# A change to a kernel

A Trainium2 kernel in raw Bass. Each change is traced through the code before it is run; then its result is given, and at the end why.

## The inputs

From the reference program:

~~~python
D_MODEL = 2048
BATCH = 1
SEQ = 256
DEPTH = 1
DEC_BATCH = 8
DEC_SEQ = 4
PAST_LEN = 2048
PAGE_SIZE = 128
N_HEADS = 16
N_KV_HEADS = 4
HEAD_DIM = 64
Q_GROUP = N_HEADS // N_KV_HEADS
ATTN_WIDTH = N_HEADS * HEAD_DIM
KV_WIDTH = N_KV_HEADS * HEAD_DIM
WINDOW = 128
ATTN_BLOCK = 128
ROPE_THETA = 10000.0
POOL_WINDOWS = (2, 4, 8, 16)
N_POOL_GROUPS = 4
POOL_WIDTH = D_MODEL // 2
POOL_GROUP = POOL_WIDTH // N_POOL_GROUPS
POOL_OUT_GROUP = D_MODEL // N_POOL_GROUPS
POOL_HIST = max(POOL_WINDOWS) - 1
IN_WIDTH = ATTN_WIDTH + 2 * KV_WIDTH + POOL_WIDTH + 2 * D_MODEL
PEER_HEADS = 8
N_KEYS = 128
N_EXPERTS = N_KEYS * N_KEYS
D_KEY = 256
HALF_KEY = D_KEY // 2
PEER_TOPK = 16
PEER_CHUNK = 128
ALPHA = (2.0 * DEPTH) ** 0.25
BETA = (8.0 * DEPTH) ** -0.25
LN_EPS = 1e-5
NEG_INF = -1e30
kernel_name = 'hybrid_pool_swa_peer_decode_step'
_drawn_inputs = setup_inputs
def setup_inputs(seed: int = 0) -> dict:
    key = jax.random.key(seed)
    ks = jax.random.split(key, 24)
    f32 = jnp.float32
    buf = min(WINDOW, PAST_LEN)
    nrm = lambda k, shape, scale: jax.random.normal(k, shape, f32) * scale
    return {
        'x_prompt': nrm(ks[0], (BATCH, SEQ, D_MODEL), 1.0),
        'x_sample': nrm(ks[1], (DEC_BATCH, DEC_SEQ, D_MODEL), 1.0),
        'cache_k': nrm(ks[2], (DEC_BATCH, buf, N_KV_HEADS, HEAD_DIM), 1.0),
        'cache_v': nrm(ks[3], (DEC_BATCH, buf, N_KV_HEADS, HEAD_DIM), 1.0),
        'state_pool': nrm(ks[4], (DEC_BATCH, POOL_HIST, POOL_WIDTH), 1.0),
        'w_in': nrm(ks[5], (D_MODEL, IN_WIDTH), D_MODEL ** -0.5),
        'b_in': nrm(ks[6], (IN_WIDTH,), 0.02),
        'attn_sinks': nrm(ks[7], (N_HEADS,), 0.5),
        'w_attn_br': nrm(ks[8], (ATTN_WIDTH, D_MODEL), ATTN_WIDTH ** -0.5),
        'w_pool': nrm(ks[9], (N_POOL_GROUPS, POOL_GROUP, POOL_OUT_GROUP), POOL_GROUP ** -0.5),
        'pool_scale': 1.0 + nrm(ks[10], (N_POOL_GROUPS, POOL_OUT_GROUP), 0.1),
        'w_out': nrm(ks[11], (D_MODEL, D_MODEL), BETA * D_MODEL ** -0.5),
        'ln1_g': 1.0 + nrm(ks[12], (D_MODEL,), 0.02),
        'ln1_b': nrm(ks[13], (D_MODEL,), 0.02),
        'w_query': nrm(ks[14], (D_MODEL, PEER_HEADS * D_KEY), D_MODEL ** -0.5),
        'sub_keys': nrm(ks[15], (PEER_HEADS, 2, N_KEYS, HALF_KEY), HALF_KEY ** -0.5),
        'peer_u': nrm(ks[16], (N_EXPERTS, D_MODEL), D_MODEL ** -0.5),
        'peer_v': nrm(ks[17], (N_EXPERTS, D_MODEL), BETA),
        'ln2_g': 1.0 + nrm(ks[18], (D_MODEL,), 0.02),
        'ln2_b': nrm(ks[19], (D_MODEL,), 0.02),
    }
def setup_inputs(seed=0):
    import zlib
    import numpy as np
    out = dict(_drawn_inputs(seed))
    spreads = {}
    factors = {'b_in': 2.763, 'attn_sinks': 8.0, 'ln2_g': 2.841, 'ln2_b': 2.912}
    for name, (base, spread) in spreads.items():
        noise = np.random.default_rng([zlib.crc32(name.encode()), seed]).standard_normal(out[name].shape)
        drawn = base * np.exp(spread * noise) if base else spread * noise
        out[name] = __import__('jax').numpy.asarray(drawn.astype(out[name].dtype))
    for name, factor in factors.items():
        out[name] = (out[name] * factor).astype(out[name].dtype)
    return out
~~~

## The kernel

This version passes the check below. Parts that the changes do not touch are left out, as marked.

~~~python
from contextlib import ExitStack
import numpy as np
import concourse.bass as bass
from concourse import mybir
F32 = mybir.dt.float32
F32R = mybir.dt.float32r
U32 = mybir.dt.uint32
ALU = mybir.AluOpType
ACT = mybir.ActivationFunctionType
AX_X = mybir.AxisListType.X
P = 128
D = 2048
# ... lines 13 to 15 left out
T = SEQ + NS
# ... lines 17 to 25 left out
ALPHA = 2.0 ** 0.25
EPS = 1e-5
NEG = -1e30
SCALE = HD ** -0.5
KT = D // P
# ... lines 31 to 34 left out
PHASES = {"u": (8, 1), "kv": (4, 1), "q": (8, 1), "gates": (32, 1), "pool": (2, 8), "attn": (8, 2),
          "out": (16, 1), "query": (16, 1), "peer_u": (128, 1), "peer_v": (128, 2)}
UNIT0, OUT0 = {}, {}
_u = _o = 0
for _name, (_n, _k) in PHASES.items():
    UNIT0[_name], OUT0[_name] = _u, _o
# ... lines 41 to 56 stand in the diff
ROT = (0, 1, 3, 4)
KEY_BANK = (2, 5)
TW = T + 8
CONST = {}
_c = 0
for _name, _n in (("ident", 128), ("cos", T), ("sin", T), ("mask", 2 * WIN), ("smask", WIN + NS),
# ... lines 63 to 68 left out
for _name, _n in (("b_in", 52), ("scale", 16), ("sink", 16), ("ssink", 4), ("g1", 16), ("b1", 16),
# ... lines 70 to 96 left out
class Tally:
    def __init__(self, sem):
        self.sem, self.base, self.k = sem, 0, 0
    def inc(self, instruction):
        instruction.then_inc(self.sem, 1)
        self.k += 1
        return self.base + self.k
# ... lines 104 to 109 left out
def layer(nc, xT, w_in, w_pool, w_attn, w_out, w_query, keysT, peer_u, peer_v, vecs, consts,
# ... lines 111 to 113 left out
    with ctx:
        def sb(name, shape, dt=F32):
            return ctx.enter_context(nc.sbuf_tensor(name, shape, dt))
        def sem(name):
            return ctx.enter_context(nc.semaphore(name))
# ... lines 119 to 123 left out
        R = sb("R", [P, KT, T])
        ah = sb("a_hi", [P, KT, T], F32R)
        al = sb("a_lo", [P, KT, T], F32R)
        vec = sb("vec", [P, VECS])
        cst = sb("cst", [P, CONSTS])
        ones = sb("ones", [P, P])
        tiny = sb("tiny", [P, 2])
# ... lines 131 to 152 left out
        GG, o_front = carve(0, 32, T)
# ... lines 154 to 186 left out
        SQ = GG[:, 26:28, :]
        SUMF, SQF, FIRST, VAR, RS0 = (GG[:, n, :] for n in (22, 23, 24, 25, 28))
# ... lines 189 to 205 left out
        MEAN, o = carve(o, T)
# ... lines 207 to 211 left out
        GS, o_ab = carve(o_ab, TOKS, P)
        ps = ctx.enter_context(nc.psum_tensor("ps", [P, 8, 512], F32))
        SB4 = ps[:, 2:6, :]
        TB = ps[:, 6, :]
        OB = ps[:, 7, :]
# ... lines 217 to 222 stand in the diff
            return cst[:, CONST[name][0]:CONST[name][1]]
        def V(name):
            return vec[:, VEC[name][0]:VEC[name][1]]
        loaded = [sem(f"half_loaded_{n}") for n in range(4)]
        hi_ready, lo_ready = sem("hi_ready"), sem("lo_ready")
        outs_done = sem("outs_done")
        ev_act, ev_dve = sem("evicted_by_act"), sem("evicted_by_dve")
# ... lines 230 to 248 left out
        ln_pe, ln_dve, n_aff, n_hi, n_lo = (sem(n) for n in (
            "ln_pe", "ln_dve", "ln_scaled", "h_hi", "h_lo"))
        n_full, y_affine = sem("h_ready"), sem("y_affine_by_dve")
        ln_mean, ln_pcentred = sem("ln_mean"), sem("ln_centred_by_pool")
        ln_centred, ln_var, ln_sqrt, y_normed = (sem(n) for n in (
            "ln_centred", "ln_variance", "ln_sqrt", "y_normed"))
        shifted, squared, sq_added = sem("r_shifted"), sem("r_squared"), sem("square_added")
# ... lines 256 to 270 left out
        def bc(ap, axis, n):
            a = ap.unsqueeze(axis)
            shape = list(a.shape)
            shape[axis] = n
            return a.broadcast_to(shape)
        def block_piece(sp, b, s, n, i=None):
# ... lines 277 to 282 left out
            if n == 0 and i is not None:
                sp.wait_ge(act_ready, 8 * (2 * i + s + 1))
                for m in range(2):
                    sp.wait_ge(a_stored[m], 16 * (2 * i + s + 3) + 1)
            sp.dma_start(dst, src).then_inc(blk_in[s], 16)
        def gate_bank(j, t):
            return ps[:, 2 + 2 * (j % 2) + t // 2, 256 * (t % 2):256 * (t % 2) + 256].rearrange(
                "p (s e) -> p s e", s=2)
        def own_rows(t, odd):
            return t[64 * odd:64 * odd + 64, 8:16, SEQ:T].rearrange("p (a n) t -> p a n t", a=2)
        def own_cols(odd):
            return OB[64 * odd:64 * odd + 64, :].rearrange("p (a g n t) -> p a g n t", a=2, g=2, n=QG)[:, :, odd]
# ... lines 295 to 312 stand in the diff
            def add_square(e):
                ve.wait_ge(squared, KT * n + e + 1)
# ... lines 315 to 322 stand in the diff
            def low(e):
                if n == 0:
                    ve.wait_ge(gr_hi, e + 1)
                    ve.scalar_tensor_tensor(out=bl[:, e, 0:T], in0=R[:, e, :], scalar=V("g1")[:, e:e + 1],
                                            in1=bh[:, e, 0:T].bitcast(F32), op0=ALU.mult, op1=ALU.subtract)\
                        .then_inc(gr_lo, 1)
# ... lines 329 to 335 stand in the diff
            ve.tensor_tensor(FIRST, R[:, 0, :], R[:, 1, :], ALU.add).then_inc(ln_dve, 1)
            for e in range(2, 4):
                take(e)
            ve.wait_ge(ln_pe, 3 * n + 1)
# ... lines 340 to 384 stand in the diff
                else:
                    ve.wait_ge(ln_centred, own_tiles.index(e) + 1)
                ve.tensor_tensor(R[:, e, :], R[:, e, :], RSTD, ALU.mult).then_inc(n_aff, 1)
                if e - 2 >= AFFINE:
                    affine(e - 2)
            for e in range(KT - 2, KT):
                affine(e)
        def norm_pool(pool):
            pool.wait_ge(ln_mean, 2)
# ... lines 394 to 409 stand in the diff
                out = HO[c][r, P * (g // 2):P * (g // 2) + P]
                for kb, pr in enumerate(probs):
                    last = pe.matmul(out, VN[:, kb, g * HD:g * HD + HD], pr[:, g, :],
                                     start=(kb == 0), stop=(kb == len(probs) - 1))
            return last
        @block.sync
        def _(sp):
            def load(src, u0, i, j):
                for h in range(2):
                    sp.wait_ge(lo_ready, 2 * (u0 + j) + h - 3 + i * 4)
                    sp.dma_start(raw[:, j % 2, h * HU:h * HU + HU], src[:, h * HU:h * HU + HU])\
                        .then_inc(loaded[2 * (j % 2) + h], 16)
            def stream(src, u0, n, first=0):
                with sp.Fori(0, n // 2) as i:
                    for j in range(2):
                        load(src[first + 2 * i + j], u0, i, j)
            for q in range(PIECES):
                x, s = slice(2 * q, 2 * q + 2), slice(W8 * q, W8 * q + W8)
                sp.dma_start(R[:, x, :], xT[:, x, :]).then_inc(x_loaded[q], 16)
                for u in range(FIRST_UNITS):
                    sp.dma_start(first_w(u, raw, RAW2)[:, s], w_in[u, :, s]).then_inc(w_loaded[q][u], 16)
            sp.dma_start(vec[:, :], vecs).then_inc(vec_in, 16)
            for u in (4, 5):
                for h in range(2):
                    sp.wait_ge(w0_lo, FIRST_UNITS * (4 * h + 3) + u - 3)
                    sp.dma_start(raw[:, u % 2, h * HU:h * HU + HU], w_in[u, :, h * HU:h * HU + HU])\
                        .then_inc(loaded[2 * (u % 2) + h], 16)
            sp.dma_start(cst[:, :], consts).then_inc(consts_in, 16)
            sp.dma_start(SIN, stT).then_inc(state_in, 16)
            stream(w_in, 6, 18, first=6)
            sp.wait_ge(d_split, PG)
            sp.wait_ge(u_stored, 32)
            sp.wait_ge(q_rope, 2)
            sp.dma_start(KC, kcT).then_inc(caches_in, 16)
            sp.dma_start(VC, vc).then_inc(caches_in, 16)
# ... lines 445 to 448 left out
            sp.wait_ge(h_pv, 2 * QG)
            sp.wait_ge(kv_stored, 32)
            sp.dma_start(R[:, :, :], xT).then_inc(x_again, 16)
            stream(w_out, UNIT0["out"], 8)
            sp.wait_ge(ev_dve, DVE_EV0["attn"] + KT)
            sp.dma_start(SK, keysT).then_inc(keys_in, 16)
            stream(w_out, UNIT0["out"] + 8, 8, first=8)
            stream(w_query, UNIT0["query"], 16)
            stream(peer_u, UNIT0["peer_u"], (BLOCKS - 1) * 8)
            sp.wait_ge(g_stored, 64 * WITH + 65)
            for n in range(2):
                sp.wait_ge(a_stored[n], 33)
            for j in range(8):
                load(peer_u[(BLOCKS - 1) * 8 + j], UNIT0["peer_u"] + (BLOCKS - 1) * 8, 0, j)
                block_piece(sp, j // 4, j // 4, j % 4)
            with sp.Fori(0, BLOCKS // 2 - 1) as i:
                for s in range(2):
                    for j in range(8):
                        load(peer_v[16 * i + 8 * s + j], UNIT0["peer_v"] + 8 * s, 8 * i, j)
                        if j < 4:
                            block_piece(sp, 2 * i + s + 2, s, j, i)
# ... lines 470 to 477 stand in the diff
        @block.gpsimd
        def _(pool):
            def lower_half(j, h, mark):
                pool.wait_ge(hi_ready, mark)
                s = slice(h * HU, h * HU + HU)
                pool.tensor_tensor(wl[:, j, s], raw[:, j, s], wh[:, j, s].bitcast(F32),
                                   ALU.subtract).then_inc(lo_ready, 1)
# ... lines 485 to 494 left out
        def _(act):
            def hi(phase, i, j):
                units, per = PHASES[phase]
                act.wait_ge(outs_done, OUT0[phase] + (i + j) * per + 1)
                k = (j + 1) % 2
                for h in range(2):
                    act.wait_ge(loaded[2 * k + h], 16 * ((UNIT0[phase] - FIRST_UNITS) // 2 + (j + 1) // 2 + 1) + i * 8)
                    s = slice(h * HU, h * HU + HU)
                    act.activation(wh[:, k, s], raw[:, k, s], ACT.Copy).then_inc(hi_ready, 1)
            def wait_out(phase, n):
                act.wait_ge(outs_done, OUT0[phase] + n + 2)
            def units(phase, n, first, body, step=2):
                with act.Fori(0, n // step) as i:
                    for j in range(step):
                        hi(phase, first + step * i, j)
                        body(first + step * i, j)
# ... lines 511 to 513 left out
            for q in range(PIECES):
                x, s = slice(2 * q, 2 * q + 2), slice(W8 * q, W8 * q + W8)
                act.wait_ge(x_loaded[q], 16)
                act.activation(ah[:, x, :], R[:, x, :], ACT.Copy).then_inc(x_hi, 1)
# ... lines 518 to 524 left out
            def ev_u(i, j, bank=None):
                bank = j if bank is None else bank
                wait_out("u", i + j)
                bias = V("b_in")[:, bass.ds(i + j, 1)]
                act.activation(UP[:, bass.ds(i + j, 1), 16:16 + SEQ], ps[:, bank:bank + 1, 0:SEQ], ACT.Identity,
                               bias=bias)
                act.activation(US[:, bass.ds(i + j, 1), :, 16:20].rearrange("p a b s -> p (a b) s"),
                               ps[:, bank, SEQ:T].rearrange("p (b s) -> p b s", b=DB),
                               ACT.Identity, bias=bias).then_inc(ev_act, 1)
            act.wait_ge(outs_done, 2)
            for h in range(2):
                act.wait_ge(loaded[h], 16)
                s = slice(h * HU, h * HU + HU)
                act.activation(wh[:, 0, s], raw[:, 0, s], ACT.Copy).then_inc(hi_ready, 1)
# ... lines 539 to 541 left out
            act.activation(bh[:, :, T:T + 1], V("g1").unsqueeze(2), ACT.Copy).then_inc(gb_hi, 1)
            act.activation(bh[:, :, T + 1:T + 2], V("b1").unsqueeze(2), ACT.Copy).then_inc(gb_hi, 1)
            act.wait_ge(ev_act, 8)
            act.activation(HOUT.rearrange("p (a s) -> p a s", a=8), UP[:, :, 16 + SEQ - HIST:], ACT.Copy)\
                .then_inc(u_rows, 1)
            act.activation(UOUT.rearrange("p (a s) -> p a s", a=8 * DB),
                           US[:, :, :, 16:20].rearrange("p a b s -> p (a b) s"), ACT.Copy).then_inc(u_rows, 1)
            act.wait_ge(x_lo, 8)
            def ev_kv(i, j):
                wait_out("kv", i + j)
                act.activation(R[:, bass.ds(8 + i + j, 1), :], ps[:, j:j + 1, 0:T], ACT.Identity,
                               bias=V("b_in")[:, bass.ds(8 + i + j, 1)]).then_inc(ev_act, 1)
            def ev_q(i, j):
                wait_out("q", i + j)
                act.activation(R[:, bass.ds(i + j, 1), :], ps[:, j:j + 1, 0:T], ACT.Identity,
                               bias=V("b_in")[:, bass.ds(12 + i + j, 1)]).then_inc(ev_act, 1)
            def ev_gate(i, j):
                wait_out("gates", i + j)
                act.activation(GG[:, bass.ds(i + j, 1), :], ps[:, j % 2:j % 2 + 1, 0:T], ACT.Sigmoid,
                               bias=V("b_in")[:, bass.ds(20 + i + j, 1)]).then_inc(ev_act, 1)
# ... lines 562 to 570 left out
            for j in range(SAMPLE_UNITS):
                if j == 0:
                    act.wait_ge(v_turned, 1)
                    act.wait_ge(d_split, PG)
                    act.activation(VN, TB.rearrange("p (a b) -> p a b", a=2), ACT.Copy).then_inc(v_copied, 1)
                    act.activation(VS[0:NS, :], OB[0:NS, 0:KW], ACT.Copy).then_inc(v_copied, 1)
# ... lines 577 to 584 left out
                if j == 6:
                    act.wait_ge(s_pt, 1)
                    act.activation(CS, TB.rearrange("p (a b) -> p a b", a=4), ACT.Copy).then_inc(s_ptc, 1)
                    act.activation(SM[0:NS, 0:2, :].rearrange("p a b -> p (a b)"),
                                   ps[0:NS, 2, :], ACT.Copy).then_inc(s_ptc, 1)
                hi("gates", 0, j)
                if j == 7:
                    act.wait_ge(s_pv, 1)
                    for odd in range(2):
                        act.activation(own_rows(bh, odd), own_cols(odd), ACT.Copy).then_inc(s_oh, 1)
# ... lines 595 to 599 left out
            with act.Fori(0, QG) as m:
                first = SAMPLE_UNITS + HEAD_UNITS * m
                for j in range(HEAD_UNITS):
# ... lines 603 to 609 left out
                    if j in (3, 4, 5):
# ... lines 611 to 613 left out
                        act.activation(dst, TB.rearrange("p (a b) -> p a b", a=4), ACT.Copy).then_inc(h_ptc, 1)
# ... lines 615 to 619 left out
            act.dma_start(k_shift, k_nat[:, DS:, :]).then_inc(stored, 16)
            act.dma_start(v_shift, vc[DS:, :, :]).then_inc(stored, 16)
            act.dma_start(st_shift, st_nat[:, DS:, :]).then_inc(stored, 16)
            for j in range(2):
                hi("pool", 0, j)
# ... lines 625 to 645 stand in the diff
            ev_query(NHALF - 1)
            def ev_peer(i, j):
                wait_out("peer_u", 8 * i + j)
                if j % 4 == 0:
                    act.wait_ge(a_stored[j // 4], 16 * i + 1)
                act.activation(ST[:, j // 4, j % 4, :], ps[:, j % 2, 0:T], ACT.Gelu).then_inc(ev_act, 1)
            def store_half(i, half):
                act.wait_ge(ev_act, ACT_EV0["peer_u"] + 8 * i + 4 * half + 4)
# ... lines 654 to 680 left out
            with act.Fori(BEFORE + WITH + 1, BLOCKS) as i:
                peer_block(i)
            with act.Fori(0, 60) as i:
                for j in range(2):
                    hi("peer_v", 2 * i, j)
# ... lines 686 to 696 stand in the diff
                               bias=V("b2")[:, e:e + 1]).then_inc(y_normed, 1)
        @block.vector
        def _(ve):
            own = Tally(dve)
            def link(instruction):
                ve.wait_ge(dve, own.inc(instruction))
            for s in (h_prob, h_ol, g_ev):
                ve.sem_inc(s, 1)
            ve.memset(tiny[:, :], 0.0)
            ve.memset(ones[:, :], 1.0 / D).then_inc(ones_set, 1)
            ve.wait_ge(ones_set, 1)
            for q in range(PIECES):
                x, s = slice(2 * q, 2 * q + 2), slice(W8 * q, W8 * q + W8)
                ve.wait_ge(x_hi, q + 1)
                ve.tensor_tensor(al[:, x, :], R[:, x, :], ah[:, x, :].bitcast(F32), ALU.subtract).then_inc(x_lo, 1)
                for u in range(FIRST_UNITS):
                    ve.wait_ge(w0_hi, FIRST_UNITS * q + u + 1)
                    ve.tensor_tensor(first_w(u, wl, WL2)[:, s], first_w(u, raw, RAW2)[:, s],
                                     first_w(u, wh, WH2)[:, s].bitcast(F32), ALU.subtract).then_inc(w0_lo, 1)
# ... lines 716 to 719 left out
            ve.wait_ge(ev_act, 8)
            for n, name in enumerate(("g1", "b1")):
                ve.wait_ge(gb_hi, n + 1)
                ve.tensor_tensor(bl[:, :, T + n:T + n + 1], V(name).unsqueeze(2),
                                 bh[:, :, T + n:T + n + 1].bitcast(F32), ALU.subtract).then_inc(gb_lo, 1)
# ... lines 725 to 727 left out
            for g in range(PG):
# ... lines 729 to 748 left out
                ve.tensor_tensor(bl[:, t, 0:T], PD, bh[:, t, 0:T].bitcast(F32), ALU.subtract).then_inc(d_split, 1)
# ... lines 750 to 753 left out
            def rope(a, b, t0, t1, n, done):
# ... lines 755 to 761 left out
                last.then_inc(done, 1)
            ve.wait_ge(ev_act, 12)
# ... lines 764 to 766 left out
            for n in range(2):
                m = slice(2 * n, 2 * n + 2)
                ve.wait_ge(ev_act, ACT_EV0["q"] + 4 * n + 4)
                rope(qp[:, 0, m], qp[:, 1, m], RT[0][:, m], RT[1][:, m], 2, q_rope)
            def softmax(buf, n, sink, x, shifted):
                link(ve.tensor_reduce(SX[:, 0, x], buf[:, :, 0:n], AX_X, ALU.max))
                link(ve.tensor_tensor(SX[:, 0, x], SX[:, 0, x], sink, ALU.max))
                ve.tensor_tensor(SX[:, 1, x], sink, SX[:, 0, x], ALU.subtract).then_inc(shifted, 1)
                ve.tensor_tensor(buf[:, :, 0:n], buf[:, :, 0:n], bc(SX[:, 0, x], 2, n), ALU.subtract)\
                    .then_inc(shifted, 1)
            def divide(buf, n, x, exped, value, done):
# ... lines 778 to 781 left out
                ve.tensor_tensor(buf[:, :, 0:n], buf[:, :, 0:n], bc(SX[:, 3, x], 2, n), ALU.mult)\
                    .then_inc(done, 1)
# ... lines 784 to 815 left out
            join_halves(QS, lambda r, half: R[r, half:half + 1, :]).then_inc(h_q, 1)
            with ve.Fori(0, QG) as m:
# ... lines 818 to 827 left out
                join_halves(QS, lambda r, half: R[r, bass.ds(2 * m + 2 + half, 1), :]).then_inc(h_q, 1)
                for c, n in ((0, WIN), (1, 2 * WIN)):
                    divide(SM if c == 0 else SP_, n, slice(4 * c, 4 * c + 4), h_exp, 4 * m + 2 * c + 2, h_prob)
                for c in range(2):
                    ve.wait_ge(h_oh, 2 * m + c + 1)
                    ve.tensor_tensor(o_tiles(bl, m, c), HO[c].rearrange("p (a b) -> p a b", a=2),
                                     o_tiles(bh, m, c).bitcast(F32), ALU.subtract).then_inc(h_ol, 1)
                own.stop(QG)
            for o in range(16):
                ve.wait_ge(outs_done, OUT0["pool"] + o + 2)
                ve.scalar_tensor_tensor(out=GG[:, o, :], in0=ps[:, ROT[o % 4], 0:T], scalar=V("scale")[:, o:o + 1],
                                        in1=GG[:, o, :], op0=ALU.mult, op1=ALU.mult).then_inc(ev_dve, 1)
            ve.wait_ge(ev_dve, 16)
            with ve.Fori(0, 4) as i:
                own.start(i, 4 * 3)
                for j in range(4):
                    o = 4 * i + j
                    ve.wait_ge(outs_done, OUT0["attn"] + o + 2)
                    m = ps[:, ROT[j]:ROT[j] + 1, 0:T]
                    link(ve.tensor_tensor(m, m, GG[:, bass.ds(16 + o, 1), :], ALU.mult))
                    link(ve.tensor_tensor(m, m, GG[:, bass.ds(o, 1), :], ALU.add))
                    link(ve.tensor_copy(ah[:, bass.ds(o, 1), :], m))
                    ve.tensor_tensor(al[:, bass.ds(o, 1), :], m, ah[:, bass.ds(o, 1), :].bitcast(F32),
                                     ALU.subtract).then_inc(ev_dve, 1)
                own.stop(4)
            ve.wait_ge(x_again, 16)
            def take_out(e):
                ve.wait_ge(outs_done, OUT0["out"] + e + 2)
# ... lines 856 to 863 stand in the diff
                ve.tensor_copy(SC[:, :, l, :], ps[0:TC, KEY_BANK[l % 2], 0:CH * P].rearrange("p (c n) -> p c n", c=CH))\
                    .then_inc(sc_ev, 1)
            def ev_query(l):
                a = ps[:, ROT[l % 4], :]
                ve.wait_ge(outs_done, OUT0["query"] + l + 2)
                if l >= 2:
                    ve.wait_ge(ev_act, ACT_EV0["query"] + l - 1)
                link(ve.tensor_copy(gb[:, l % 2, :], a[:, T:T + 2]))
                link(ve.scalar_tensor_tensor(out=QT[:, l % 2, :], in0=MEAN, scalar=gb[:, l % 2, 0:1],
                                             in1=a[:, 0:T], op0=ALU.mult, op1=ALU.subtract))
                ve.tensor_tensor(QT[:, l % 2, :], QT[:, l % 2, :], RSTD, ALU.mult).then_inc(q_normed, 1)
            def h_tile(e):
                link(ve.tensor_tensor(R[:, e, :], R[:, e, :], LNP[0], ALU.subtract))
                ve.tensor_tensor(R[:, e, :], R[:, e, :], RSTD, ALU.mult).then_inc(n_aff, 1)
            def h_low(e):
                ve.wait_ge(n_full, e + 2)
                ve.tensor_tensor(al[:, e:e + 2, :], R[:, e:e + 2, :], ah[:, e:e + 2, :].bitcast(F32),
                                 ALU.subtract).then_inc(n_lo, 1)
            for l in range(NHALF):
# ... lines 883 to 892 stand in the diff
            ve.tensor_scalar(R[:, :, :], R[:, :, :], ALPHA, None, ALU.mult).then_inc(y_init, 1)
            ve.wait_ge(sc_ev, NHALF + 2)
            def hold(mark):
                ve.wait_ge(dve, mark)
                ve.tensor_copy(tiny[:, 1:2], tiny[:, 0:1])
            def top16(lists):
                def stage(make):
                    for n, (scores, best, index) in enumerate(lists):
                        for c in range(CH):
                            mark = own.inc(make(scores[:, c], best[:, c], index[:, c]))
# ... lines 903 to 953 left out
            e1, marks = ps[:, 6, :].rearrange("p (t e) -> p t e", t=TOKS), {}
# ... lines 955 to 962 left out
            def one_hots(i, j):
                ve.tensor_tensor(OH[:, j % 2, 0], iotas, spread(I2T, i, j), ALU.is_equal)
                ve.wait_ge(dve, marks["e1"])
# ... lines 966 to 968 left out
            def gate_step(i, j, ahead):
# ... lines 970 to 980 left out
                ve.tensor_tensor(to[:, :, :, TOKS * j:TOKS * j + TOKS].rearrange("p a e t -> p t (a e)"),
                                 both[:, :, 0, :], GS, ALU.add).then_inc(g_ev, 1)
# ... lines 983 to 994 left out
            def gate(s, e):
# ... lines 996 to 999 left out
                ve.tensor_tensor(bl[:, 8 * s + e, 0:T], AB[:, s, e, :], bh[:, 8 * s + e, 0:T].bitcast(F32),
                                 ALU.subtract).then_inc(act_ready, 1)
            def take(o, j, i):
                ve.wait_ge(outs_done, OUT0["peer_v"] + i + o + 2)
                ve.tensor_tensor(R[:, j, :], R[:, j, :], ps[:, ROT[(o + 2) % 4], 0:T], ALU.add).then_inc(ev_dve, 1)
# ... lines 1005 to 1009 left out
            def v_block(i, s):
                ve.wait_ge(blk_in[1 - s], 64 * (i + s + 1))
                ve.wait_ge(outs_done, OUT0["peer_v"] + 32 * i + 16 * s + 1)
                gate(1 - s, 0)
                for u in range(8):
                    if u < 7:
                        gate(1 - s, u + 1)
                    for j in range(2):
                        take(16 * s + 2 * u + j, 2 * u + j, 32 * i)
            with ve.Fori(0, BLOCKS // 2 - 1) as i:
                own.start(i, 32)
                for s in range(2):
                    v_block(i, s)
                own.stop(BLOCKS // 2 - 1)
            v_block(BLOCKS // 2 - 1, 0)
            def take_last(e):
# ... lines 1026 to 1034 stand in the diff
                out = ps[:, bank, 0:cols]
                for n, (t, k) in enumerate(tiles):
                    w = wh[:, slot, t * P:t * P + P]
                    if t % 8 == 0:
                        pe.wait_ge(hi_ready, 2 * u + t // 8 + 1)
# ... lines 1040 to 1043 left out
                for n, (t, k) in enumerate(tiles):
# ... lines 1045 to 1049 left out
            def a_op(t):
                return lambda k: t[:, k, 0:T]
            FULL = [(k, k) for k in range(KT)]
            def unit(phase, evicted, ev0, i, j, mh, ml, m_wait=None):
                pe.wait_ge(evicted, ev0 + i + j - 1)
                product(j % 2, j % 2, FULL, mh, ml, UNIT0[phase] + i + j, m_wait)
            def units(phase, n, first, evicted, ev0, t, step=2):
                with pe.Fori(0, n // step) as i:
                    for j in range(step):
                        unit(phase, evicted, ev0, first + step * i, j, a_op(t[0]), a_op(t[1]))
# ... lines 1060 to 1071 left out
            def first_low(q, u):
                pe.wait_ge(w0_lo, FIRST_UNITS * q + u + 1)
                for k in (2 * q, 2 * q + 1):
                    last = pe.matmul(ps[:, u, 0:T], first_w(u, wl, WL2)[:, k * P:k * P + P], ah[:, k, :],
                                     start=False, stop=(k == KT - 1))
                return last
            for q in range(PIECES - 1):
                for u in range(FIRST_UNITS):
                    first_products(q, u, ah, x_hi)
                    if u:
                        first_products(q, u - 1, al, x_lo)
                first_products(q, FIRST_UNITS - 1, al, x_lo)
                for u in range(FIRST_UNITS):
                    first_low(q, u)
            for u in range(FIRST_UNITS):
                first_products(PIECES - 1, u, ah, x_hi)
                first_products(PIECES - 1, u, al, x_lo)
                first_low(PIECES - 1, u).then_inc(outs_done, 1)
            for n in range(4):
# ... lines 1091 to 1098 stand in the diff
            pe.wait_ge(consts_in, 16)
            for c in range(2):
                for v in range(2):
                    pe.transpose(TB[:, (2 * c + v) * P:(2 * c + v + 1) * P], V2[:, v, c * P:c * P + P], ident)
            for v in range(2):
                last = pe.transpose(OB[0:NS, v * P:v * P + P], V2[:, v, SEQ:T], ident)
            last.then_inc(v_turned, 1)
            for j in range(SAMPLE_UNITS):
                if j == 3:
                    pe.wait_ge(q_side, 1)
                    pe.wait_ge(caches_in, 32)
                    for b in range(DB):
                        out = ps[:, 2, :].rearrange("p (n b i) -> p n b i", n=HEADS, b=DB)[:, :, b, :]
# ... lines 1112 to 1181 left out
            pe.wait_ge(ev_act, ACT_EV0["gates"] + 32)
            for u in range(2):
                for o in range(8):
                    n = 8 * u + o
                    if n >= 4:
                        pe.wait_ge(ev_dve, n - 3)
# ... lines 1188 to 1190 left out
            def pairs(phase, i, j, mh, ml, first=0):
                for o in range(2):
                    pe.wait_ge(ev_dve, DVE_EV0[phase] + 2 * i + 2 * j + o - 3)
# ... lines 1194 to 1198 left out
            def out_unit(i, j, m_wait=None):
                unit("out", ev_dve, DVE_EV0["out"], i, j, a_op(ah), a_op(al), m_wait=m_wait)
            out_unit(0, 0, m_wait=(ev_dve, DVE_EV0["attn"]))
# ... lines 1202 to 1219 left out
            def q_unit(i, j):
                l = 4 * i + j
                pe.wait_ge(ev_act, ACT_EV0["query"] + l - 3)
                product(ROT[j], j % 2, FULL, lambda k: bh[:, k, 0:T + 2], lambda k: bl[:, k, 0:T + 2],
                        UNIT0["query"] + l, cols=T + 2)
            def key_scores(l, j):
                pe.wait_ge(ev_act, ACT_EV0["query"] + l + 1)
# ... lines 1227 to 1229 left out
                for c in range(CH):
                    last = pe.matmul(ps[0:TC, b:b + 1, c * P:c * P + P], QT[:, j, c * TC:c * TC + TC], rhs,
                                     start=True, stop=True)
                last.then_inc(r_pe, 1)
            early, late = range(KT - 2), range(KT - 2, KT)
            pe.wait_ge(gb_lo, 2)
            for j in range(2):
# ... lines 1237 to 1243 stand in the diff
            for j in range(2):
                q_unit(0, 2 + j)
                key_scores(j, j)
            with pe.Fori(1, 4) as i:
                for j in range(4):
                    q_unit(i, j)
# ... lines 1250 to 1259 stand in the diff
                for j in range(8):
                    u_unit(8 * i, j)
            for j in range(8):
                if j == 6:
                    pe.wait_ge(r_idx, 1)
                    for src, dst in ((I1, ps[:, 4, :]), (I2, ps[:, 5, :]), (GA, ps[:, 6, :])):
                        for c in range(CH):
                            last = pe.transpose(dst[:, c * TC:c * TC + TC],
                                                src[:, c].rearrange("p h k -> p (h k)"), ident[0:TC, 0:TC])
                        last.then_inc(r_pe, 1)
                u_unit(8 * (BEFORE - 1), j)
# ... lines 1271 to 1287 left out
            def v_unit(i, s, j):
                if j == 1:
                    pe.wait_ge(ev_act, ACT_EV0["peer_u"] + 128)
                pairs("peer_v", 16 * i + 8 * s, j,
                      lambda k: bh[:, 8 * s + k, 0:T], lambda k: bl[:, 8 * s + k, 0:T], first=2)
            with pe.Fori(0, BLOCKS // 2 - 1) as i:
# ... lines 1294 to 1297 left out
            pe.wait_ge(act_ready, 8 * BLOCKS - 8)
            with pe.Fori(0, 4) as n:
                for j in range(2):
                    pairs("peer_v", 112 + 2 * n, j, a_op(bh), a_op(bl), first=2)
            pe.wait_ge(act_ready, 8 * BLOCKS)
            for j in range(8):
# ... lines 1304 to 1310 stand in the diff
           w_pool, pool_scale, w_out, ln1_g, ln1_b, w_query, sub_keys, peer_u, peer_v, ln2_g, ln2_b):
    import concourse.bacc as bacc
    from concourse.bass_utils import run_bass_kernel_spmd
    r = np.arange(32)
# ... lines 1315 to 1321 left out
    x = np.concatenate([np.asarray(x_prompt).reshape(SEQ, D), np.asarray(x_sample).reshape(NS, D)])
    (cache_k, cache_v, state_pool, w_in, b_in, attn_sinks, w_attn_br, w_pool, pool_scale, w_out, ln1_g, ln1_b,
     w_query, sub_keys, peer_u, peer_v, ln2_g, ln2_b) = (np.asarray(a) for a in (
         cache_k, cache_v, state_pool, w_in, b_in, attn_sinks, w_attn_br, w_pool, pool_scale, w_out, ln1_g,
         ln1_b, w_query, sub_keys, peer_u, peer_v, ln2_g, ln2_b))
    unit = KT * P
# ... lines 1328 to 1332 left out
        np.repeat(attn_sinks.reshape(KVH, QG).T, NS, axis=0),
        ln1_g.reshape(KT, P).T, ln1_b.reshape(KT, P).T, ln2_g.reshape(KT, P).T, ln2_b.reshape(KT, P).T], axis=1)
# ... lines 1335 to 1371 left out
~~~

## The check

Each version is built for the chip and then run in the instruction-level simulator with its race detector on. The run must end, and the outputs must be finite and agree with the reference within bounds. A version can fail by a data race, a semaphore race, a deadlock, NaN or inf, wrong values, a read of memory that it has not written, or a refusal by the build. The simulator fills memory that was never written with NaN and refuses most reads of bytes that still belong to an earlier tile.

## Change 1, to the kernel above

~~~diff
--- before.py
+++ after.py
@@ -41,16 +41,22 @@
     _u += _n
     _o += _n * _k
 UNITS = _u
+BLOCKS = 16
 ACT_EV0 = {"u": 0, "kv": 8, "q": 12, "gates": 20, "query": 52, "peer_u": 68}
 DVE_EV0 = {"pool": 0, "attn": 16, "out": 32, "peer_v": 48}
+NORM_EV0 = DVE_EV0["out"], DVE_EV0["peer_v"] + 16 * (BLOCKS - 1)
 SAMPLE_UNITS = 8
 HEAD_UNITS = (32 - SAMPLE_UNITS) // QG
-POOL_PAIRS = range(1, 8)
-AFFINE = 12
-BLOCKS = 16
+POOL_PAIRS = range(2, 8)
+AFFINE = 13
+TOK3 = T // 3
 BEFORE, WITH = 5, 9
 TOKS = T // (WITH * 8)
 TG = TOKS * 8
+H_FIRST = 2
+def h_pair(l):
+    e = 2 * (l - H_FIRST)
+    return range(e, e + 2) if 0 <= e < D // P else ()
 FIRST_UNITS = 4
 PIECES = 8
 W8 = KT * P // PIECES
@@ -217,6 +223,10 @@
         SUM, SUMSQ = ps[:, 2, 0:T], ps[:, 5, 0:T]
         LNP = (OB[:, 0:T], ps[:, 2, 0:T])
         TMP, RSTD = ps[:, 5, 0:T], TB[:, 0:T]
+        STAT = ps[0:TOK3, 3, 0:3], ps[0:TOK3, 4, 0:3]
+        S3 = GG[0:TOK3, 29, 128:146].rearrange("p (n c) -> p n c", c=3)
+        RP, RP1 = ps[0:TOK3, 4, 3:6], ps[0:TOK3, 4, 6:9]
+        ONE, DIAG = GG[0:TOK3, 29, 0:P], GG[0:TOK3, 30, :].rearrange("p (c t) -> p c t", c=3)
         HO = (OB[:, 0:256], OB[:, 256:512])
         ident = cst[:, CONST["ident"][0]:CONST["ident"][1]]
         def C(name):
@@ -295,18 +305,28 @@
         def o_tiles(t, m, c):
             return t[:, 8:16, c * P:c * P + P].rearrange("p (a b) t -> p a b t", a=2)[
                 :, :, bass.ds(m, 1), :].rearrange("p a b t -> p a (b t)")
-        def norm_first(ve, own, link, n, done, take):
+        def tile_shifted(engine, n, e):
+            if e < 4:
+                engine.wait_ge(shifted, 4 * n + e + 1)
+            else:
+                engine.wait_ge(ev_dve, NORM_EV0[n] + e + 1)
+        def norm_first(ve, own, link, n, take, scale):
+            marks, done = {}, NORM_EV0[n]
             def centre(e):
                 ve.wait_ge(ev_dve, done + e + 1)
                 ve.scalar_tensor_tensor(out=R[:, e, :], in0=TB[:, 0:T], scalar=-float(KT // 2), in1=R[:, e, :],
                                         op0=ALU.mult, op1=ALU.add).then_inc(shifted, 1)
+            def centre_ahead(e):
+                marks[e] = own.inc(ve.scalar_tensor_tensor(
+                    out=R[:, e, :], in0=TB[:, 0:T], scalar=-float(KT // 2) / scale, in1=R[:, e, :],
+                    op0=ALU.mult, op1=ALU.add))
             def add_sum(e):
-                ve.wait_ge(shifted, KT * n + e + 1)
+                tile_shifted(ve, n, e)
                 if e == 0:
                     marks["sum"] = own.inc(ve.tensor_copy(SUM, R[:, e, :]))
                     return
                 ve.wait_ge(dve, marks["sum"])
-                if e < KT - 1:
+                if e < KT - 2:
                     marks["sum"] = own.inc(ve.tensor_tensor(SUM, SUM, R[:, e, :], ALU.add))
                 else:
                     ve.tensor_tensor(SUMF, SUM, R[:, e, :], ALU.add).then_inc(ln_dve, 1)
@@ -315,8 +335,8 @@
                 if e == 0:
                     ve.tensor_copy(SUMSQ, SQ[:, 0]).then_inc(sq_added, 1)
                     return
-                ve.wait_ge(sq_added, (KT - 1) * n + e)
-                if e < KT - 1:
+                ve.wait_ge(sq_added, (KT - 2) * n + e)
+                if e < KT - 2:
                     ve.tensor_tensor(SUMSQ, SUMSQ, SQ[:, e % 2], ALU.add).then_inc(sq_added, 1)
                 else:
                     ve.tensor_tensor(SQF, SUMSQ, SQ[:, e % 2], ALU.add).then_inc(ln_dve, 1)
@@ -329,7 +349,6 @@
             def finish(e):
                 add_sum(e)
                 add_square(e)
-            marks = {}
             for e in range(2):
                 take(e)
             ve.wait_ge(ev_dve, done + 2)
@@ -340,45 +359,64 @@
             for e in range(4):
                 centre(e)
             for e in range(4, KT):
+                if e > 6:
+                    finish(e - 1)
+                centre_ahead(e)
+                ve.wait_ge(dve, marks[e])
                 take(e)
-                centre(e)
-                for f in {4: (0, 1), 5: (2, 3)}.get(e, (e - 2,)):
+                for f in {4: (0, 1), 5: (2, 3), 6: (4, 5)}.get(e, ()):
                     finish(f)
+                for f in {4: (0, 1), 5: (2, 3), 6: (4, 5)}.get(e, (e - 1,)):
                     low(f)
-            for e in range(KT - 2, KT):
-                finish(e)
-            for e in range(KT - 2, KT):
-                low(e)
+            low(KT - 1)
         def norm_tile(act, n, e):
-            act.wait_ge(shifted, KT * n + e + 1)
+            tile_shifted(act, n, e)
             if e >= 2:
-                act.wait_ge(sq_added, (KT - 1) * n + e - 1)
+                act.wait_ge(sq_added, (KT - 2) * n + e - 1)
             act.activation(SQ[:, e % 2], R[:, e, :], ACT.Square).then_inc(squared, 1)
             if n == 0:
                 act.activation(bh[:, e, 0:T], R[:, e, :], ACT.Copy, scale=V("g1")[:, e:e + 1]).then_inc(gr_hi, 1)
-        def norm_stats(ve, link, n):
-            ve.wait_ge(ln_pe, 3 * n + 2)
+        def norm_stats(ve, link):
+            ve.wait_ge(ln_pe, 2)
             ve.tensor_copy(MEAN, LNP[0]).then_inc(ln_mean, 1)
-            ve.wait_ge(ln_mean, n + 1)
+            ve.wait_ge(ln_mean, 1)
             link(ve.tensor_tensor(VAR, LNP[0], MEAN, ALU.mult))
-            ve.wait_ge(ln_pe, 3 * n + 3)
+            ve.wait_ge(ln_pe, 3)
             ve.scalar_tensor_tensor(out=TMP, in0=LNP[1], scalar=EPS, in1=VAR, op0=ALU.add, op1=ALU.subtract)\
                 .then_inc(ln_var, 1)
-            ve.wait_ge(ln_sqrt, n + 1)
+            ve.wait_ge(ln_sqrt, 1)
             link(ve.reciprocal(RSTD, VAR))
             link(ve.tensor_copy(RS0, RSTD))
             link(ve.tensor_tensor(VAR, RSTD, RS0, ALU.mult))
             link(ve.scalar_tensor_tensor(out=VAR, in0=TMP, scalar=-0.5, in1=VAR, op0=ALU.mult, op1=ALU.mult))
             link(ve.scalar_tensor_tensor(out=RSTD, in0=VAR, scalar=1.5, in1=RSTD, op0=ALU.add, op1=ALU.mult))
-        def norm_last(ve):
+        def norm_last(ve, link):
             by_pool = [2 * p + j for p in POOL_PAIRS for j in range(2)]
             own_tiles = [e for e in range(KT) if e not in by_pool]
             def affine(e):
                 ve.wait_ge(n_aff, KT + e + 1)
                 ve.tensor_scalar(R[:, e, :], R[:, e, :], V("g2")[:, e:e + 1], V("b2")[:, e:e + 1],
                                  ALU.mult, ALU.add).then_inc(y_affine, 1)
-            for e in own_tiles:
+            def centre(e):
                 ve.tensor_tensor(R[:, e, :], R[:, e, :], LNP[0], ALU.subtract).then_inc(ln_centred, 1)
+            mean, var, dev, w = (S3[:, n] for n in range(4))
+            ve.wait_ge(ln_pe, 3 + 2)
+            link(ve.tensor_copy(mean, STAT[0]))
+            link(ve.tensor_tensor(w, STAT[0], mean, ALU.mult))
+            ve.wait_ge(ln_mean, 2)
+            centre(own_tiles[0])
+            ve.wait_ge(ln_pe, 3 + 3)
+            ve.scalar_tensor_tensor(out=var, in0=STAT[1], scalar=EPS, in1=w, op0=ALU.add, op1=ALU.subtract)\
+                .then_inc(ln_var, 1)
+            ve.wait_ge(ln_sqrt, 2)
+            link(ve.reciprocal(RP, dev))
+            link(ve.tensor_tensor(w, RP, var, ALU.mult))
+            link(ve.scalar_tensor_tensor(out=w, in0=RP, scalar=-0.5, in1=w, op0=ALU.mult, op1=ALU.mult))
+            link(ve.scalar_tensor_tensor(out=RP1, in0=w, scalar=1.5, in1=RP, op0=ALU.add, op1=ALU.mult))
+            ve.tensor_tensor(DIAG, bc(ident[0:TOK3, 0:TOK3], 1, 3), bc(RP1, 2, TOK3), ALU.mult).then_inc(ln_dve, 1)
+            for e in own_tiles[1:]:
+                centre(e)
+            ve.wait_ge(ln_pe, 3 + 4)
             for e in range(KT):
                 if e in by_pool:
                     ve.wait_ge(ln_pcentred, by_pool.index(e) // 2 + 1)
@@ -394,16 +432,40 @@
             for p in POOL_PAIRS:
                 r = R[:, 2 * p:2 * p + 2, :]
                 pool.tensor_tensor(r, r, bc(MEAN, 1, 2), ALU.subtract).then_inc(ln_pcentred, 1)
-        def norm_act(act, n):
-            act.wait_ge(ln_var, n + 1)
+        def norm_act(act):
+            act.wait_ge(ln_var, 1)
             act.activation(VAR, TMP, ACT.Sqrt).then_inc(ln_sqrt, 1)
         def norm_c(pe, n):
             pe.wait_ge(ln_dve, 3 * n + 1)
             pe.matmul(TB[:, 0:T], ones[:, :], FIRST, start=True, stop=True).then_inc(ln_pe, 1)
-        def norm_sums(pe, n):
-            for k, total in enumerate((SUMF, SQF)):
-                pe.wait_ge(ln_dve, 3 * n + 2 + k)
-                pe.matmul(LNP[k], ones[:, :], total, start=True, stop=True).then_inc(ln_pe, 1)
+        def norm_sums(pe):
+            pe.wait_ge(ln_dve, 2)
+            pe.matmul(LNP[0], ones[:, :], SUMF, start=True, stop=False)
+            tile_shifted(pe, 0, KT - 1)
+            pe.matmul(LNP[0], ones[:, :], R[:, KT - 1, :], start=False, stop=True).then_inc(ln_pe, 1)
+            pe.wait_ge(ln_dve, 3)
+            pe.matmul(LNP[1], ones[:, :], SQF, start=True, stop=False)
+            pe.wait_ge(squared, KT)
+            pe.matmul(LNP[1], ones[:, :], SQ[:, (KT - 1) % 2], start=False, stop=True).then_inc(ln_pe, 1)
+        def last_sums(pe):
+            def columns(k, a, start):
+                for c in range(3):
+                    last = pe.matmul(STAT[k][:, c:c + 1], a[:, c * TOK3:c * TOK3 + TOK3],
+                                     ones[:, 0:1], start=(start and c == 0), stop=(not start and c == 2))
+                return last
+            sums = SUMF, SQF
+            last = R[:, KT - 1, :], SQ[:, (KT - 1) % 2]
+            pe.wait_ge(ln_dve, 3 + 3)
+            pe.matmul(LNP[0], ones[:, :], SUMF, start=True, stop=False)
+            for k in range(2):
+                columns(k, sums[k], True)
+            tile_shifted(pe, 1, KT - 1)
+            pe.matmul(LNP[0], ones[:, :], last[0], start=False, stop=True)
+            columns(0, last[0], False).then_inc(ln_pe, 1)
+            pe.wait_ge(squared, 2 * KT)
+            columns(1, last[1], False).then_inc(ln_pe, 1)
+            pe.wait_ge(ln_dve, 3 + 4)
+            pe.matmul(RSTD, ONE, DIAG.rearrange("p c t -> p (c t)"), start=True, stop=True).then_inc(ln_pe, 1)
         def values(pe, c, probs):
             for g in range(KVH):
                 r = slice(64 * (g % 2), 64 * (g % 2) + 64)
@@ -470,8 +532,8 @@
             stream(peer_v, UNIT0["peer_v"] + 112, 16, first=112)
             for e in range(0, KT, 2):
                 if e < AFFINE:
-                    sp.wait_ge(y_normed, e + 2)
-                else:
+                    sp.wait_ge(y_normed, min(e + 2, AFFINE))
+                if e + 2 > AFFINE:
                     sp.wait_ge(y_affine, e + 2 - AFFINE)
                 sp.dma_start(yT[:, e:e + 2, :], R[:, e:e + 2, :]).then_inc(stored, 16)
             sp.wait_ge(stored, 16 * (3 + KT // 2))
@@ -625,21 +687,21 @@
             units("attn", 8, 0, lambda i, j: None)
             for l in range(KT):
                 hi("out", l - l % 2, l % 2)
-                for e in {4: (0, 1), 5: (2, 3)}.get(l, (l - 2,) if l > 5 else ()):
+                for e in {4: (0, 1), 5: (2, 3), 6: (4, 5)}.get(l, (l - 1,) if l > 6 else ()):
                     norm_tile(act, 0, e)
-            norm_tile(act, 0, KT - 2)
             hi("query", 0, 0)
             norm_tile(act, 0, KT - 1)
-            norm_act(act, 0)
+            norm_act(act)
             def ev_query(l):
                 act.wait_ge(q_normed, l + 1)
                 act.activation(QT[:, l % 2, :], QT[:, l % 2, :], ACT.Identity, scale=-1.0,
                                bias=gb[:, l % 2, 1:2]).then_inc(ev_act, 1)
-                g, b = V("g1")[:, l:l + 1], V("b1")[:, l:l + 1]
-                act.wait_ge(n_aff, l + 1)
-                act.activation(ah[:, l, :], R[:, l, :], ACT.Identity, scale=g, bias=b).then_inc(n_hi, 1)
-                act.wait_ge(n_hi, l + 1)
-                act.activation(R[:, l, :], R[:, l, :], ACT.Identity, scale=g, bias=b).then_inc(n_full, 1)
+                for e in h_pair(l):
+                    g, b = V("g1")[:, e:e + 1], V("b1")[:, e:e + 1]
+                    act.wait_ge(n_aff, e + 1)
+                    act.activation(ah[:, e, :], R[:, e, :], ACT.Identity, scale=g, bias=b).then_inc(n_hi, 1)
+                    act.wait_ge(n_hi, e + 1)
+                    act.activation(R[:, e, :], R[:, e, :], ACT.Identity, scale=g, bias=b).then_inc(n_full, 1)
             for l in range(1, NHALF):
                 hi("query", l - l % 2, l % 2)
                 ev_query(l - 1)
@@ -686,11 +748,15 @@
             for u in range(8):
                 if u < 7:
                     hi("peer_v", 120 + u - u % 2, u % 2)
-                for e in range(max(2 * u - 4, 0), max(2 * u - 2, 0)):
+                for e in {2: range(5)}.get(u, (2 * u - 1, 2 * u) if u > 2 else ()):
                     norm_tile(act, 1, e)
-            for e in range(KT - 4, KT):
-                norm_tile(act, 1, e)
-            norm_act(act, 1)
+                if u == 6:
+                    act.activation(tiny[:, 1:2], tiny[:, 0:1], ACT.Sqrt)
+            norm_tile(act, 1, KT - 1)
+            act.wait_ge(ln_pe, 3 + 2)
+            act.activation(MEAN, LNP[0], ACT.Copy).then_inc(ln_mean, 1)
+            act.wait_ge(ln_var, 2)
+            act.activation(S3[:, 2], S3[:, 1], ACT.Sqrt).then_inc(ln_sqrt, 1)
             for e in range(AFFINE):
                 act.wait_ge(n_aff, KT + e + 1)
                 act.activation(R[:, e, :], R[:, e, :], ACT.Identity, scale=V("g2")[:, e:e + 1],
@@ -856,8 +922,8 @@
                 ve.scalar_tensor_tensor(out=R[:, e, :], in0=R[:, e, :], scalar=ALPHA, in1=ps[:, e % 2, 0:T],
                                         op0=ALU.mult, op1=ALU.add).then_inc(ev_dve, 1)
             ve.wait_ge(ev_dve, DVE_EV0["attn"] + KT)
-            norm_first(ve, own, link, 0, DVE_EV0["out"], take_out)
-            norm_stats(ve, link, 0)
+            norm_first(ve, own, link, 0, take_out, ALPHA)
+            norm_stats(ve, link)
             ve.sem_inc(sc_ev, 2)
             def key_scores_copy(l):
                 ve.wait_ge(r_pe, l + 1)
@@ -883,10 +949,10 @@
                 if l >= 2:
                     key_scores_copy(l - 2)
                 ev_query(l)
-                h_tile(l)
-                if l % 2 and l > 1:
-                    h_low(l - 3)
-            h_low(KT - 2)
+                for e in h_pair(l):
+                    h_tile(e)
+                for e in h_pair(l - 1)[0:1]:
+                    h_low(e)
             for l in range(NHALF - 2, NHALF):
                 key_scores_copy(l)
             ve.wait_ge(n_lo, KT // 2)
@@ -1026,9 +1092,9 @@
                 ve.wait_ge(outs_done, OUT0["peer_v"] + 16 * (BLOCKS - 1) + e + 2)
                 ve.tensor_tensor(R[:, e, :], R[:, e, :], ps[:, ROT[(e + 2) % 4], 0:T], ALU.add).then_inc(ev_dve, 1)
             ve.wait_ge(act_ready, 8 * BLOCKS)
-            norm_first(ve, own, link, 1, DVE_EV0["peer_v"] + 16 * (BLOCKS - 1), take_last)
-            norm_stats(ve, link, 1)
-            norm_last(ve)
+            link(ve.memset(ONE, 1.0))
+            norm_first(ve, own, link, 1, take_last, 1.0)
+            norm_last(ve, link)
         @block.tensor
         def _(pe):
             def product(bank, slot, tiles, mh, ml, u, m_wait=None, cols=T):
@@ -1091,8 +1157,7 @@
                 if n >= 2:
                     pe.wait_ge(ev_act, n + 3)
                 product(FIRST_UNITS + n % 2, n % 2, FULL, a_op(ah), a_op(al), UNIT0["u"] + FIRST_UNITS + n)
-            units("kv", 4, 0, ev_act, ACT_EV0["kv"], x)
-            units("q", 8, 0, ev_act, ACT_EV0["q"], x)
+            units("kv", 12, 0, ev_act, ACT_EV0["kv"], x)
             def gate_unit(first, j):
                 unit("gates", ev_act, ACT_EV0["gates"], first, j, a_op(ah), a_op(al))
             pe.wait_ge(ev_act, 12)
@@ -1237,7 +1302,7 @@
                 pe.wait_ge(ev_dve, DVE_EV0["out"] + KT - 1 + j)
                 first_queries(j, early)
                 if j == 0:
-                    norm_sums(pe, 0)
+                    norm_sums(pe)
             for j in range(2):
                 first_queries(j, late).then_inc(outs_done, 1)
             pe.wait_ge(keys_in, 16)
@@ -1250,10 +1315,10 @@
                     key_scores(4 * i + j - 2, j % 2)
             pe.wait_ge(n_hi, KT)
             pe.wait_ge(n_lo, KT // 2)
-            def u_unit(i, j):
-                unit("peer_u", ev_act, ACT_EV0["peer_u"], i, j, a_op(ah), a_op(al))
+            def u_unit(i, j, back=0):
+                unit("peer_u", ev_act, ACT_EV0["peer_u"] - back, i, j, a_op(ah), a_op(al))
             for j in range(8):
-                u_unit(0, j)
+                u_unit(0, j, back=2 if j < 2 else 0)
                 if j < 2:
                     key_scores(NHALF - 2 + j, j)
             with pe.Fori(1, BEFORE - 1) as i:
@@ -1304,7 +1369,7 @@
                 v_unit(BLOCKS // 2 - 1, 1, j)
                 if j == 1:
                     norm_c(pe, 1)
-            norm_sums(pe, 1)
+            last_sums(pe)
 def _axes(a, shape, order):
     return np.ascontiguousarray(a.reshape(shape).transpose(order))
 def kernel(x_prompt, x_sample, cache_k, cache_v, state_pool, w_in, b_in, attn_sinks, w_attn_br,
~~~

### Trace

1. The diff, in order.
 - Constants: `BLOCKS` moves up; new `NORM_EV0`, `TOK3`, `h_pair`; `POOL_PAIRS` becomes 2..7, `AFFINE` 13.
 - Views: `STAT` (banks 3, 4), `RP`/`RP1` (bank 4), `S3`/`ONE` (`GG` tile 29), `DIAG` (`GG` tile 30).
 - `norm_first`: `centre_ahead` before `take`. `SUM`/`SUMSQ` end at tile 14, and `shifted`, `sq_added` and `ev_dve` waits change.
 - `norm_stats` serves norm 0 only. `norm_last` computes statistics by token.
 - PE: `norm_sums` and `last_sums` add tile 15 themselves.
 - SP output waits; ACT tile schedules, pairs in `ev_query`, early `Sqrt`, `MEAN` by ACT.
 - DVE: `h_tile`/`h_low` by pair, `memset(ONE)`.
 - PE: `kv` and `q` loops merged; `u_unit(..., back=2)`.

2. Constants. T = 256+32 = 288, so `TOK3` = 96. `NORM_EV0` = (32, 48+240 = 288), the `done` values passed before. `h_pair(l)` is empty for l<2, gives (0,1) at l=2, (14,15) at l=9, then is empty. `()[0:1]` and `range[0:1]` are both legal.

3. Views. `GG[0:96, 29, 128:146]` is 18 columns, giving n=6, c=3. `DIAG` is 3x96 = 288, the whole tile. Other printed norm tiles are 22 to 28, with no overlap. Does another buffer live at tiles 29 and 30? The carving lines are left out. `ve.wait_ge(act_ready, 8 * BLOCKS)` precedes `memset(ONE)`, so all gate inputs have been consumed by then. The printed lines show no later user.

4. `centre_ahead` arithmetic. Norm 0: R − (8/ALPHA)·TB, then `take_out` multiplies by ALPHA and adds the product, leaving −8·TB as `centre` does. Norm 1: scale 1.0 and `take_last` only adds. `ve.wait_ge(dve, marks[e])` orders the pair.
 Is the old R[e] complete in norm 1? Its previous take is `ev_dve` number 48+224+e+1 = 273+e, at most 288. `centre(3)` waited for 292 earlier. Closed. In norm 0, R comes from the DMA that `ve.wait_ge(x_again, 16)` covers.

5. Semaphore totals. `shifted`: tiles 0..3, 4 per norm, and `4 * n + e + 1` agrees. `sq_added`: tiles 0..13, 14 per norm; `(KT - 2) * n + e` at e=14 asks for 14 or 28, exactly supplied. `squared`: 16 per norm; PE asks 16 and 32. `ln_dve`: FIRST, SUMF, SQF = 1, 2, 3, then 4, 5, 6, DIAG 7. `ln_pe`: 1, 2, 3, then `norm_c` 4, then 5, 6, 7. `ln_mean`: DVE 1, ACT 2, the second behind `ln_pe` 5. All waits match.

6. Deadlock in norm 0? Finished tiles: 0,1 at e=4; 2,3 at 5; 4,5 at 6; then e−1 through 14. ACT runs 0,1 after `hi` l=4; 2,3 at 5; 4,5 at 6; then l−1. At l=6, ACT tile 5 asks `sq_added` 4, supplied by square 3 at e=5. At e=7 DVE waits for square 6, which needs take 6, square 4 added, and `hi` l=7, which needs unit 6 done; take 6 already proved that. At e=15 `finish(14)` needs ACT tile 14 after `hi` l=15, which needs unit 14. PE's unit 15 wants `ev_dve` 32+14, already past. Tile 15 comes after `hi("query", 0, 0)`, which needs unit 15; PE can run it. No cycle.

7. Deadlock in norm 1? ACT at u=2 takes 0..4. Tile 4 needs take 4 and `sq_added` 17, i.e. square 2, added at e=5 after take 5. Output 5 belongs to unit u=2, whose weights `hi` prepared at u=1. At e=8 `finish(7)` needs ACT u=4: `hi` waits for output 7, and PE's output 7 waits `ev_dve` 288+7−3 = 292, past. At u=7 tiles 13, 14 have no `hi` before them. `finish(14)` at e=15 is met, then take 15. No cycle.

8. SQ slot reuse. Tile 15 writes `SQ[:, 1]` after `sq_added` 14 (28), so square 13 has been consumed. PE reads it after `squared`. Closed.

9. `norm_sums`. SUMF holds tiles 0..14; `tile_shifted(pe, 0, 15)` waits `ev_dve` 48, then R[15] is added. LNP[1] is bank 2, shared with SUM. PE starts it after `ln_dve` 3, later than DVE's last SUM read. TMP in bank 5 is written only after SQF and `ln_pe` 3.

10. `last_sums` banks. Banks 3 and 4 held outputs 12 and 13 (`ROT[(e+2)%4]`). PE waits `ln_dve` 6, whose instruction follows a DVE wait on `ev_dve` 303, so both takes are complete. Take 15 reads bank 1, which PE does not touch. No collision.
 Written bits: only c=0 has start, and it clears bank × three quadrants. Columns 1 and 2 find clear bits and overwrite; tile 15's products find set bits and add. This is the first idiom of the Trainium skill's PSUM page: `first_mm` once, disjoint columns. Its page also says `last_mm` changes nothing, so columns 0 and 1 lacking stop is harmless to the hardware.

11. Operands. `columns`: lhsT [128,96], rhs [128,1], out [96,1]. Final: lhsT `ONE` [96,128], rhs [96,288], out [128,288] in bank 6. DIAG[p,c,t] = ident[p,t]·RP1[p,c], so column 96c+t carries token 96c+t, matching STAT's layout. Each DVE instruction has at most one PSUM input (STAT[1] with w, RP with var, RP1 with ident). Newton: w = −0.5·RP²·var, RP1 = (w+1.5)·RP, correct. Dependent steps are linked, and `dev` is awaited by `ln_sqrt` 2.

12. MEAN by ACT. `ln_pe` 5 hangs on the tile-15 column product, after the LNP[0] product, so bank 7 is complete. DVE reads bank 7 only after `ln_mean` 2, so ACT and DVE do not meet there. Pool rewrites R[4:16] after `ln_mean` 2: PE's read of R[15] has ended, DVE's sums ended before `ln_dve` 6, and ACT's squares precede its copy in a strict FIFO queue. DVE centres tiles 0..3, the complement of Pool's.
 RSTD in bank 6 is overwritten after `ln_dve` 7, past all TB reads.

13. The early `Sqrt` reads tiny[:,0], zeroed at the start, and writes tiny[:,1]. `hold` writes that column in top16, long before; ACT has since waited on later `ev_dve` counts. Finite and ordered.

14. Output. `y_normed` totals 13, `y_affine` 3 (13, 14, 15). SP at e=12 waits `min(14, 13)` and `y_affine` 1; at e=14 it waits 3. DVE affines 13 at e=15, then 14 and 15. Complete.

15. Query pairs. `h_tile` at l=2..9, `h_low` at 3..10 gives `n_lo` 8. ACT does the pair right after its own `ev_query(l)`, so `h_low` of pair l−1 waits on work already reachable. `n_hi`, `n_full` reach 16. MEAN stays for later queries, and OB is read through l=9 with no printed query-phase writer.

16. `kv`+`q` merged: UNIT0 8+4 = 12 and ACT_EV0 8+4 = 12, so waits are identical. `back=2`: unit 0 writes bank 0 after `ev_act` 65, which is query 12 (ROT[0]); unit 1 writes bank 1 after 66, query 13. Queries 14 and 15 are in banks 3 and 4. Unit 2 waits 69, unit 0's eviction. Closed.

17. Weighing. No fault was found in counts, banks, arithmetic or orders. The riskiest new access is the STAT accumulation in banks 3 and 4, closed by `pe.wait_ge(ln_dve, 3 + 3)` and the single start per bank. Left open are the hidden carve of `GG` tiles 29 and 30 and how the simulator treats columns without stop. The forecast is a pass.

Verdict before the run: it passes the check (chance of passing: 82 in 100).

### Result

The version passed the check. It also gave the right result on a Trainium2 chip.

## Why change 1 passed

A near version deadlocked:

~~~text
DeadlockException: Deadlock detected!
simulate(): machine quiescent with 5 timeline(s) still parked — deadlock:
  The program has branches, so an instruction said to be still to come may never run.
  Core 0: SP is stuck at I-920 (DMACopy, kernel.py:538): y_normed (Sem199) is 13 and must be >= 14. Everything found on this core that adds to it has run; ACT I-2618 (Activation, kernel.py:762) is the last in program order.
  Core 0: PE is stuck at I-12328 (EventSemaphore, just after kernel.py:468): barrier_Pool_Activation_PE_DVE_SP_release (Sem97) is 0 and must be >= 1. PL I-12335 (EventSemaphore) would add 4, but comes 1 instruction after I-12334, where PL is stuck.
[cut]
~~~

From that version to this one:

~~~diff
--- before.py
+++ after.py
@@ -533,6 +533,6 @@
             for e in range(0, KT, 2):
                 if e < AFFINE:
-                    sp.wait_ge(y_normed, e + 2)
-                else:
+                    sp.wait_ge(y_normed, min(e + 2, AFFINE))
+                if e + 2 > AFFINE:
                     sp.wait_ge(y_affine, e + 2 - AFFINE)
                 sp.dma_start(yT[:, e:e + 2, :], R[:, e:e + 2, :]).then_inc(stored, 16)
~~~

The likeliest place to break was the output loop. `AFFINE` went from 12 to the odd 13, while `sp` stores tiles in pairs, so the pair 12, 13 now has two producers.

ACT runs `for e in range(AFFINE)` and raises `y_normed` 13 times in all, for tiles 0 to 12. DVE's `affine` raises `y_affine` three times, for 13, 14 and 15.

The near version had `sp.wait_ge(y_normed, e + 2)`. At e = 12 that asks for 14. The message shows exactly this: SP stuck at its DMACopy, "y_normed (Sem199) is 13 and must be >= 14", with every adder already run. The PE line is likely only the closing barrier, waiting behind SP.

`min(e + 2, AFFINE)` caps the demand at 13. The cap alone would leave tile 13 unguarded, because the old `else` skipped `y_affine` for that pair. `if e + 2 > AFFINE:` adds the wait for `y_affine` >= 1 at e = 12. At e = 14 only `y_affine` >= 3 is asked, and three increments exist. Pairs up to e = 10 ask for at most 12.

The rule, from the code and confirmed by the message, is that a wait may not exceed the total its producers supply. A store fed by two engines, each raising its own semaphore and neither waiting for the other, also needs both waits. A version with only the cap was not run.

The trace in hindsight. The forecast was right. Step 14 decided it: it counts 13 and 3 increments, then min(14, 13) with `y_affine` 1 at e = 12, and 3 at e = 14; the recount agrees. Step 17 named the STAT accumulation as riskiest instead, but the near version's fault was in the lines of step 14.



Step 3 rested on left-out carving lines for tiles 29 and 30, and step 17 left open how columns without `stop` are treated. The simulator pass settles both for the checker. The right result on the chip gives no sign of harm from either there.

To carry over. When a change moves the boundary between two engines that finish tiles and a later loop handles tiles in pairs, recount the wait for the pair that straddles the boundary: it must not exceed either producer's total, and if each producer raises its own semaphore and neither waits for the other, it needs a wait on each of them.
